# A change to a kernel

A Trainium2 kernel in raw Bass for eight cores. Each change is traced through the code before it is run; then its result is given, and at the end why.

## The inputs

From the reference program:

~~~python
D_MODEL = 2048
BATCH = 2
SEQ = 4096
DEPTH = 1
DEC_BATCH = 8
DEC_SEQ = 64
PAST_LEN = 4096
N_HEADS = 8
HEAD_DIM = 128
ATTN_W = N_HEADS * HEAD_DIM
CONV_CH = D_MODEL - ATTN_W
CONV_WIDTH = 3
IN_COLS = 3 * ATTN_W + 3 * CONV_CH
D_FF = ((8 * D_MODEL + 3 * 256 - 1) // (3 * 256)) * 256
QBLOCK = 128
EPS = 1e-6
def setup_inputs(seed: int = 0) -> dict:
    key = jax.random.key(seed)
    ks = jax.random.split(key, 20)
    f32 = jnp.float32
    nrm = lambda k, shape, s: jax.random.normal(k, shape, f32) * s
    return {
        "x_prompt": nrm(ks[0], (BATCH, SEQ, D_MODEL), 1.0),
        "x_sample": nrm(ks[1], (DEC_BATCH, DEC_SEQ, D_MODEL), 1.0),
        "cache_k": nrm(ks[2], (DEPTH, DEC_BATCH, PAST_LEN, N_HEADS, HEAD_DIM), 1.0),
        "cache_v": nrm(ks[3], (DEPTH, DEC_BATCH, PAST_LEN, N_HEADS, HEAD_DIM), 1.0),
        "state_conv": nrm(ks[4], (DEPTH, DEC_BATCH, CONV_WIDTH - 1, CONV_CH), 1.0),
        "g_norm1": 1.0 + nrm(ks[5], (DEPTH, D_MODEL), 0.01),
        "w_in": nrm(ks[6], (DEPTH, D_MODEL, IN_COLS), D_MODEL ** -0.5),
        "g_q": 1.0 + nrm(ks[7], (DEPTH, HEAD_DIM), 0.01),
        "g_k": 1.0 + nrm(ks[8], (DEPTH, HEAD_DIM), 0.01),
        "conv_w": nrm(ks[9], (DEPTH, CONV_WIDTH, CONV_CH), CONV_WIDTH ** -0.5),
        "g_attn_out": 1.0 + nrm(ks[10], (DEPTH, ATTN_W), 0.01),
        "g_conv_out": 1.0 + nrm(ks[11], (DEPTH, CONV_CH), 0.01),
        "w_out": nrm(ks[12], (DEPTH, D_MODEL, D_MODEL), D_MODEL ** -0.5),
        "g_norm2": 1.0 + nrm(ks[13], (DEPTH, D_MODEL), 0.01),
        "w_gate": nrm(ks[14], (DEPTH, D_MODEL, D_FF), D_MODEL ** -0.5),
        "w_up": nrm(ks[15], (DEPTH, D_MODEL, D_FF), D_MODEL ** -0.5),
        "w_down": nrm(ks[16], (DEPTH, D_FF, D_MODEL), D_FF ** -0.5),
    }
~~~

## The kernel

This version passes the check below. Parts that the changes do not touch are left out, as marked.

~~~python
import contextlib
import numpy as np
import ml_dtypes
import concourse.bass as bass
import concourse.mybir as mybir
from concourse.bass_utils import run_bass_kernel_spmd
F32 = mybir.dt.float32
BF = mybir.dt.bfloat16
AF = mybir.ActivationFunctionType
ALU = mybir.AluOpType
EPS = 1e-6
NEG = -30000.0
D = 2048
DFF = 5632
NOWN = 1088
NCV = 8 * 130 + 64
class Chain:
    def __init__(self, eng, sem):
        self.eng, self.sem, self.n = eng, sem, 0
    def step(self, ins):
        self.n += 1
        ins.then_inc(self.sem, 1)
    def settle(self):
        if self.n:
            self.eng.wait_ge(self.sem, self.n)
def build():
# ... lines 27 to 30 left out
    def dout(name, shape, dt=F32):
        d[name] = nc.dram_tensor(name, list(shape), dt, kind="ExternalOutput").ap()
    def dtmp(name, shape, dt):
        d[name] = nc.dram_tensor(name, list(shape), dt, kind="Internal").ap()
    din("x_ctx", [4096, D]); din("x_own", [1024, D]); din("x_smp", [64, D]); din("ck", [4096, 1024]); din("cv", [4096, 1024])
    din("w_in", [D, 6144]); din("w_out", [D, D]); din("w_gate", [D, DFF]); din("w_up", [D, DFF])
    din("w_down", [DFF, D])
    din("g1bc", [128, D]); din("g2bc", [128, D]); din("gqbc", [128, 128]); din("gkbc", [128, 128])
    din("gaT", [128, 8]); din("gcT", [128, 8]); din("cwT", [128, 24]); din("scT", [128, 16])
    din("ident", [128, 128], BF); din("negT", [128, 128], BF); din("negU", [128, 128], BF)
    din("maskp", [128, 256], BF); din("masks", [128, 1024], BF); din("onesb", [128, 1], BF)
    dout("y_p", [1024, D]); dout("y_s", [64, D]); dout("k_p", [1024, 1024]); dout("v_p", [1024, 1024])
    dout("k_s", [64, 1024]); dout("v_s", [64, 1024]); dout("conv_pT", [128, 16]); dout("conv_sT", [128, 16])
    dtmp("k_keep", [4096, 1024], BF); dtmp("v_keep", [8, 128, 16, 256], BF); dtmp("h_keep", [128, 16, NCV], BF)
    w_in_v = d["w_in"].rearrange("(kc p) n -> p kc n", p=128)
    with contextlib.ExitStack() as es:
        uid = [0]
        def sem(name, stack=None):
            uid[0] += 1
            return (stack or es).enter_context(nc.semaphore(f"{name}_{uid[0]}"))
        def sb(name, shape, dt, stack=None):
            uid[0] += 1
            return (stack or es).enter_context(nc.sbuf_tensor(f"{name}_{uid[0]}", list(shape), dt))
        def ps(name, shape, dt, stack):
            uid[0] += 1
            return stack.enter_context(nc.psum_tensor(f"{name}_{uid[0]}", list(shape), dt))
        identb = sb("identb", [128, 128], BF); negTb = sb("negTb", [128, 128], BF); negUb = sb("negUb", [128, 128], BF)
        maskpb = sb("maskpb", [128, 256], BF); masksb = sb("masksb", [128, 1024], BF); onesb = sb("onesbs", [128, 1], BF)
        gaT = sb("gaTs", [128, 8], F32); gcT = sb("gcTs", [128, 8], F32)
        cwT = sb("cwTs", [128, 24], F32); scT = sb("scTs", [128, 16], F32)
        gqs = sb("gqs", [128, 128], F32); gkb = sb("gkb", [128, 128], F32)
        ssq_a = sb("ssq_a", [128, 9], F32); ssq_c = sb("ssq_c", [128, 9], F32)
        ra = sb("ra", [128, 9], F32); rc = sb("rc", [128, 9], F32)
# ... lines 64 to 83 stand in the diff
            mixA, mixC = mix[:, 0:8, :], mix[:, 8:16, :]
            big = sb("big", [128, 12288], BF, esM)
            with contextlib.ExitStack() as esQ:
# ... lines 87 to 98 stand in the diff
            w.append(t[:, :, :].rearrange("p a b -> p (a b)")[:, 0:8192].rearrange("p (k n) -> p k n", n=512))
# ... lines 100 to 123 stand in the diff
        def rows(bi):
            return 64 if bi == SMP else 128
        def own(bi):
            return bi < SMP and (bi // 2) % 2 == 1
        def out_rows(bi):
# ... lines 129 to 157 stand in the diff
                out_no[bi] = n_o
# ... lines 159 to 164 stand in the diff
                def load_x(bi):
                    if bi >= 2:
                        sp.wait_ge(s_hn, bi - 1)
                    src = d["x_ctx"][bi * 128:(bi + 1) * 128, :] if bi < SMP else d["x_smp"][:, :]
                    sp.dma_start(out=xb[bi % 2][:rows(bi), :], in_=src).then_inc(s_x[bi % 2], 16)
                def store(bi):
                    i2 = bi % 2
# ... lines 172 to 178 stand in the diff
                        sp.wait_ge(s_v, v_of[bi])
                        sp.dma_start(out=vp[i, i2] if bi < SMP else d["v_s"][:, :], in_=v32[r0:r1, :]).then_inc(s_vo, 16)
                    if own(bi) and i2 == 1:
                        i = bi // 4
                        sp.wait_ge(s_hb, hb_of[bi])
                        sp.dma_start(out=d["h_keep"][:, :, i * 130:(i + 1) * 130], in_=hblk[i % 2][:, :, :]).then_inc(s_hs[i % 2], 16)
                    if bi < SMP and i2 == 1:
                        P = bi // 2
                        sp.wait_ge(s_v, v_of[bi])
# ... lines 188 to 241 stand in the diff
                def front(bi):
                    R = rows(bi)
# ... lines 244 to 250 stand in the diff
                    ch.settle()
# ... lines 252 to 262 stand in the diff
                    ch.settle()
                    act.activation(out=rk[i2][:R, o:o + 4], in_=lnk[i2][:R, o:o + 4], func=AF.Exp, scale=-0.5).then_inc(s_rk, 1)
                def values(bi, hf):
                    R = rows(bi)
                    i2 = bi % 2
                    P = bi // 2
                    use = use_of[bi, f"v{hf}"]
                    r0, r1 = out_rows(bi)
                    act.wait_ge(s_mm, use + 1)
# ... lines 272 to 310 stand in the diff
                def norm_x(bi):
                    R = rows(bi)
                    i2 = bi % 2
# ... lines 314 to 395 stand in the diff
        kTh = [sb(f"kTh{i}", [128, 4096], BF, es) for i in range(2)]
        Vh = [sb(f"Vh{i}", [128, 16, 256], BF, es) for i in range(2)]
        kst = [sb(f"kstc{i}", [128, 2, 1024], BF, es) for i in range(2)]
        hTo = sb("hTo", [128, 16, NCV], BF, es)
        flat = hTo[:, :, :].rearrange("p k t -> p (k t)")
        vst = [flat[:, i * 2048:(i + 1) * 2048].rearrange("p (m n) -> p m n", m=2) for i in range(5)]
        kTs = [flat[:, (5 + i) * 2048:(6 + i) * 2048].rearrange("p (a b) -> p a b", b=128) for i in range(2)]
        wc = [big[:, i * 6144:(i + 1) * 6144].rearrange("p (j k n) -> p j k n", j=3, n=128) for i in range(2)]
        c32 = sb("c32", [128, 390], F32, es)
        u32 = [sb(f"u32{i}", [128, 390], F32, es) for i in range(2)]
        t1 = sb("t1", [128, 384], F32, es)
        oc32 = [sb(f"oc32{i}", [128, 384], F32, es) for i in range(2)]
        osqc = sb("osqc", [128, 384], F32, es)
        cacc = sb("cacc", [128, NOWN], F32, es)
        cpT = sb("cpT", [128, 16], F32, es); csT = sb("csT", [128, 16], F32, es)
        ef = [sb(f"ef{i}", [128, 3, 512], BF, es) for i in range(4)]
        tt = [sb(f"tt{i}", [128, 512], BF, es) for i in range(2)]
        lg = [sb(f"lg{i}", [128, 512], BF, es) for i in range(2)]
        rr = [sb(f"rr{i}", [128, 512], BF, es) for i in range(2)]
        wt = [sb(f"wt{i}", [128, 2, 512], BF, es) for i in range(3)]
        o32 = [sb(f"o32{i}", [128, 512], F32, es) for i in range(2)]
        osq = sb("osq", [128, 512], F32, es)
        oacc = sb("oacc", [128, NOWN], F32, es)
        pS = [ps(f"pS{i}", [128, 2, 512], F32, es) for i in range(2)]
        pR = ps("pR", [128, 512], F32, es)
        pO = ps("pO", [128, 512], F32, es)
        pX = [ps(f"pX{i}", [128, 512], F32, es) for i in range(2)]
        pC = [t[:, :].bitcast(BF).rearrange("p (a b) -> p a b", b=128) for t in pX]
        units, seqs = [], []
        for h in range(8):
            for s in range(2):
                top = 8 * s + 7
                for P in range(top, -1, -1):
                    c0 = max(0, P // 2 - 4 * s) * 128
# ... lines 430 to 433 left out
        for P in range(16, -1, -1):
# ... lines 435 to 444 left out
        for it in range(first_smp - 6):
# ... lines 446 to 451 left out
        for it in range(first_smp):
# ... lines 453 to 457 left out
        s_kvl = [[sem("kva0"), sem("kva1")], [sem("kvb0"), sem("kvb1")]]
        s_ck = [sem("ck0"), sem("ck1")]; s_cv = [sem(f"cv{i}") for i in range(5)]
        s_C = sem("C"); s_kTs = [sem("kTsA"), sem("kTsD")]
        s_S = sem("S"); s_E = sem("E"); s_f = sem("f"); s_T = sem("T"); s_L = sem("L"); s_tri = sem("tri"); s_R = sem("R")
        s_w = sem("w"); s_O = sem("O"); s_oc = sem("oc"); s_mx = sem("mx"); s_sq = sem("sq"); s_sum = sem("sum")
        s_hi = sem("hi"); s_M = sem("M"); s_ps = sem("ps")
        s_h = [sem(f"hl{i}") for i in range(3)]; s_wc = [sem("wc0"), sem("wc1")]; s_G = sem("G"); s_c = sem("c32")
        s_u = sem("u"); s_co = sem("co"); s_csq = sem("csq"); s_csum = sem("csum"); s_cs = sem("cs")
        s_out = sem("cvo"); s_ds = sem("dsc")
        release = []
        for c in range(24):
            release += [(s_c, c + 1), (s_u, c + 1), (s_co, c + 1)]
        with nc.Block() as blk:
            @blk.sync
            def _(sp):
                for h in range(8):
                    b = h % 2
                    if h >= 2:
                        sp.wait_ge(s_O, last_of[2 * (h - 2) + 1] + 1)
                    for hf in range(2):
                        sp.dma_start_transpose(out=kTh[b][:, hf * 2048:(hf + 1) * 2048].unsqueeze(1),
                                               in_=d["k_keep"][hf * 2048:(hf + 1) * 2048, h * 128:(h + 1) * 128]
                                               ).then_inc(s_kvl[hf][b], 16)
                        sp.dma_start(out=Vh[b][:, hf * 8:(hf + 1) * 8, :],
                                     in_=d["v_keep"][h, :, hf * 8:(hf + 1) * 8, :]).then_inc(s_kvl[hf][b], 16)
                    if h == 0:
                        for ti, (T0, n) in enumerate(tiles):
                            sp.dma_start(out=hTo[:, :, T0:T0 + n], in_=d["h_keep"][:, :, T0:T0 + n]).then_inc(s_h[ti], 16)
                sp.wait_ge(s_cs, 16)
                sp.dma_start(out=d["conv_pT"][:, :], in_=cpT[:, :]).then_inc(s_out, 16)
                sp.dma_start(out=d["conv_sT"][:, :], in_=csT[:, :]).then_inc(s_out, 16)
                sp.wait_ge(s_out, 32)
            @blk.gpsimd
            def _(pool):
# ... lines 492 to 503 left out
                def load_w(g):
                    if g >= 2:
                        pool.wait_ge(s_G, 9 * (g - 1))
                    for j in order:
                        c0 = 3072 + 1024 * j + g * 128
                        pool.dma_start(out=wc[g % 2][:, j, :, :], in_=w_in_v[:, :, c0:c0 + 128]).then_inc(s_wc[g % 2], 16)
# ... lines 510 to 540 left out
                for it in range(NU + 3):
# ... lines 542 to 550 left out
                    if it == first_smp:
                        for c in range(5):
                            load_values(c)
                        pool.dma_start(out=big[:, 0:8192].rearrange("p (k n) -> p k n", n=512),
                                       in_=d["w_out"].rearrange("(kc p) n -> p kc n", p=128)[:, :, 0:512]).then_inc(s_wo[0], 16)
# ... lines 556 to 564 left out
            def _(pe):
# ... lines 566 to 617 left out
                def output(ui):
                    u = units[ui]; c0 = u['c0']; h = u['h']; P = u['P']; sq = u['seq']; w = wt[ui % 3]
                    pe.wait_ge(s_w, ui + 1)
# ... lines 621 to 642 left out
                def conv(count):
                    for _ in range(count):
                        k, kc = divmod(n_cv[0], 16)
# ... lines 646 to 649 left out
                        if kc == 0:
# ... lines 651 to 654 left out
                            if k >= 2:
                                pe.wait_ge(*release[k - 2])
# ... lines 657 to 684 left out
            def _(act):
                def move_cache(c):
# ... lines 687 to 689 left out
                    act.activation(out=kTs[c % 2][:, 0:8, :], in_=pC[0][:, :, :], func=AF.Copy).then_inc(s_kTs[0], 1)
                for it in range(NU + 4):
                    if it < NU:
                        u = units[it]; c0 = u['c0']
                        act.wait_ge(s_S, it + 1)
                        if it >= 4:
                            act.wait_ge(s_w, it - 3)
                        act.activation(out=ef[it % 4][:, 0:3:2, c0:512],
                                       in_=pS[it % 2][:, :, c0:512], func=AF.Exp).then_inc(s_E, 1)
                    if 0 <= it - 2 < NU:
                        ui = it - 2
                        c0 = units[ui]['c0']
                        act.wait_ge(s_tri, ui + 1)
                        if ui >= 2:
                            act.wait_ge(s_w, ui - 1)
                        act.activation(out=rr[ui % 2][:, c0:512], in_=pR[:, c0:512], func=AF.Exp).then_inc(s_R, 1)
                    if 0 <= it - 1 < NU:
                        ui = it - 1
                        c0 = units[ui]['c0']
                        act.wait_ge(s_T, ui + 1)
                        act.activation(out=lg[ui % 2][:, c0:512], in_=tt[ui % 2][:, c0:512], func=AF.Ln, bias=1.0).then_inc(s_L, 1)
# ... lines 711 to 716 left out
                    for c in range(24):
# ... lines 718 to 723 left out
                        if done[3 * c] == it:
# ... lines 725 to 728 left out
                            act.activation(out=c32[:, :n], in_=pX[(3 * c) % 2][:, :n], func=AF.Copy).then_inc(s_c, 1)
# ... lines 730 to 732 left out
            def _(dve):
                ch = Chain(dve, s_ds)
# ... lines 735 to 745 left out
                def conv_u(c):
                    g, ti = work[c]
                    u, ph = u32[c % 2], pX[(3 * c + 1) % 2]
                    dve.wait_ge(s_c, c + 1)
# ... lines 750 to 752 left out
                    if ti < 2:
                        dve.tensor_tensor(out=u[:, :390], in0=ph[:, :390], in1=c32[:, :390], op=ALU.mult).then_inc(s_u, 1)
# ... lines 755 to 769 left out
                def conv_gate(c):
                    g, ti = work[c]
                    o, pb = oc32[c % 2], pX[(3 * c + 2) % 2]
                    T = blocks_of(c)[0][1]
# ... lines 774 to 785 left out
                for it in range(NU + 4):
                    if it < NU:
                        c0 = units[it]['c0']
# ... lines 789 to 796 left out
                    if 0 <= it - 2 < NU:
                        ui = it - 2
                        c0 = units[ui]['c0']
# ... lines 800 to 851 left out
def stage_tail(nc, d, sb, ps, sem, tr, mix, big, s_wo, ssq_a, ssq_c, lna, lnc, ra, rc):
# ... lines 853 to 856 left out
    with contextlib.ExitStack() as es:
# ... lines 858 to 860 left out
        hn = sb("hnc", [128, D], BF, es)
# ... lines 862 to 864 left out
        rs = [sb(f"rsc{i}", [128, 1], F32, es) for i in range(2)]
# ... lines 866 to 881 left out
        pT = [(as_blocks(pGt[1]), as_blocks(pUt[1]))] * 7 + [(as_blocks(pD[i][:, :]), as_blocks(pD[i + 2][:, :])) for i in range(2)]
# ... lines 883 to 888 left out
        s_rs = sem("rsc"); s_hn = sem("hnc"); s_pT = sem("pTc"); s_hA = sem("hA"); s_hD = sem("hD")
# ... lines 890 to 899 left out
        steps = []
# ... lines 901 to 907 left out
        with nc.Block() as blk:
            @blk.sync
            def _(sp):
                for hf in range(2):
                    cols = slice(hf * 1024, (hf + 1) * 1024)
                    for m, R in mblocks:
                        src = d["x_own"][m * 128:(m + 1) * 128, cols] if m < 8 else d["x_smp"][:, cols]
                        sp.dma_start(out=x1[:R, m, cols], in_=src).then_inc(s_x0[hf][m], 16)
                    if hf == 0:
                        sp.dma_start(out=gb[:], in_=d["g2bc"][:, :]).then_inc(s_g, 16)
                sp.wait_ge(s_hn, 9)
                sp.dma_start(out=x1[64:128, 8, 0:1024], in_=x1[0:64, 8, 1024:2048]).then_inc(s_fold, 16)
                for m in range(8):
                    sp.wait_ge(s_x, (NG - 1) * NDN + 4 * m + 4)
                    sp.dma_start(out=d["y_p"][m * 128:(m + 1) * 128, :], in_=x1[:, m, :]).then_inc(s_y, 16)
                sp.wait_ge(s_x, NG * NDN)
                for hf in range(2):
                    sp.dma_start(out=d["y_s"][:, hf * 1024:(hf + 1) * 1024], in_=x1[hf * 64:hf * 64 + 64, 8, 0:1024]).then_inc(s_y, 16)
                sp.wait_ge(s_y, 160)
            @blk.gpsimd
            def _(pool):
                def load_w(G):
                    wi = G % 2
                    if G >= 2:
                        pool.wait_ge(s_up, (G - 1) * NGU)
                    if G == 1:
                        pool.wait_ge(s_C, NO)
                    pool.dma_start(out=wg[wi][:, :, :], in_=wgv[:, :, G * GW:(G + 1) * GW]).then_inc(s_wg[wi], 16)
                    pool.dma_start(out=wu[wi][:, :, :], in_=wuv[:, :, G * GW:(G + 1) * GW]).then_inc(s_wu[wi], 16)
                def load_wd(G):
                    wi = G % 2
                    if G == 0:
                        pool.wait_ge(s_C, NO)
                    if G >= 2:
                        pool.wait_ge(s_dn, (G - 1) * NDN)
                    pool.dma_start(out=wd[wi][:, :, :], in_=wdv[:, 2 * G:2 * G + 2, :]).then_inc(s_wd[wi], 16)
                pool.memset(ssq_a[64:128, 8:9], 1.0).then_inc(s_one, 1)
                pool.memset(ssq_c[64:128, 8:9], 1.0).then_inc(s_one, 1)
                for nn in range(1, 4):
                    pool.dma_start(out=wo[nn], in_=w_out_v[:, :, nn * 512:(nn + 1) * 512]).then_inc(s_wo[nn], 16)
                load_w(0)
                load_wd(0)
                for G in range(NG):
                    if G + 1 < NG:
                        load_w(G + 1)
                        load_wd(G + 1)
            @blk.tensor
            def _(pe):
                def project(c):
                    m, nn = out[c]
                    R = mblocks[m][1]
                    b = c % 2
                    if m == 0:
                        pe.wait_ge(s_wo[nn], 16)
                    if c >= 2:
                        pe.wait_ge(s_fA, c - 1)
                    for kc in range(8):
                        ins = pe.matmul(pA[b][:R, :], lhsT=mix[:, kc, m * 128:m * 128 + R], rhs=wo[nn][:, kc, :],
                                        start=kc == 0, stop=kc == 7)
                    ins.then_inc(s_A, 1)
                    if c >= 2:
                        pe.wait_ge(s_fC, c - 1)
                    for kc in range(8, 16):
                        ins = pe.matmul(pC[b][:R, :], lhsT=mix[:, kc, m * 128:m * 128 + R], rhs=wo[nn][:, kc, :],
                                        start=kc == 8, stop=kc == 15)
                    ins.then_inc(s_C, 1)
# ... lines 974 to 985 left out
                def gate(G, i, c):
                    f, T0, n = gu[i]
                    b = c % 2
                    wi = G % 2
# ... lines 990 to 1001 left out
                def up(G, i, c):
                    f, T0, n = gu[i]
                    b = c % 2
                    wi = G % 2
# ... lines 1006 to 1016 left out
                for kind, G, i, c in steps:
                    wi = G % 2
# ... lines 1019 to 1023 left out
                    else:
# ... lines 1025 to 1031 left out
                        for f in range(2):
# ... lines 1033 to 1035 left out
                            else:
                                for hf in range(2):
                                    c0 = hf * 1024 + nn * 512
# ... lines 1039 to 1042 left out
            def _(act):
                ch = Chain(act, s_as)
# ... lines 1045 to 1078 left out
            def _(dve):
# ... lines 1080 to 1114 left out
                for kind, G, i, c in steps:
                    wi = G % 2
# ... lines 1117 to 1134 left out
def _consts():
# ... lines 1136 to 1138 left out
    ident = np.eye(128, dtype=np.float32).astype(bf)
    negT = np.where(k >= q, -1.0, 0.0).astype(np.float32).astype(bf)
    negU = np.where(k < q, -1.0, 0.0).astype(np.float32).astype(bf)
    maskp = np.concatenate([np.where(2 * k + m >= 128 + q, NEG, 0.0) for m in range(2)], axis=1).astype(np.float32)
    q64 = np.arange(64)[None, :]
    ms = np.where((k >= q64) | (k >= 64), NEG, 0.0).astype(np.float32)
    masks = np.concatenate([np.tile(ms, (1, 8)), np.full((128, 512), NEG, np.float32)], axis=1)
    return dict(ident=ident, negT=negT, negU=negU, maskp=maskp.astype(bf), masks=masks.astype(bf),
                onesb=np.ones((128, 1), np.float32).astype(bf))
def kernel(x_prompt, x_sample, cache_k, cache_v, state_conv, g_norm1, w_in, g_q, g_k, conv_w,
# ... lines 1149 to 1155 left out
    shared = dict(
# ... lines 1157 to 1159 left out
        gqbc=np.ascontiguousarray(np.broadcast_to(f(g_q)[0][None, :], (128, 128))),
        gkbc=np.ascontiguousarray(np.broadcast_to(f(g_k)[0][None, :], (128, 128))),
        gaT=np.ascontiguousarray(f(g_attn_out)[0].reshape(8, 128).T),
        gcT=np.ascontiguousarray(f(g_conv_out)[0].reshape(8, 128).T),
        cwT=np.ascontiguousarray(f(conv_w)[0].reshape(3, 8, 128).transpose(2, 1, 0).reshape(128, 24)),
# ... lines 1165 to 1177 left out
    R = res.results
# ... lines 1179 to 1193 left out
~~~

## The check

Each version is built for the chip and then run in the instruction-level simulator with its race detector on. The run must end, and the outputs must be finite and agree with the reference within bounds. A version can fail by a data race, a semaphore race, a deadlock, NaN or inf, wrong values, a read of memory that it has not written, or a refusal by the build. The simulator fills memory that was never written with NaN and refuses most reads of bytes that still belong to an earlier tile. The race detector takes semaphore waits and drains, with what follows from them, as order. Queue order serves between TensorE's matmuls and transposes, except in the row-tile case below; on another engine it does not order a compute instruction's write after an earlier compute instruction's read, whatever the distance. It also counts as data races, when nothing orders them, two engines on one PSUM bank and 32-partition quadrant, reads included; two matmuls from different row tiles of one tiling mode into one bank and quadrant; and two Pool instructions in which different Q7 cores both read or both write the same 16 partitions, the cores being counted from each operand's start partition. A wait on an engine's compute instruction covers its earlier compute instructions. Most reads of SBUF or PSUM bytes last written under another tensor's name are refused, padding included.

## Change 1, to the kernel above

~~~diff
--- before.py
+++ after.py
@@ -64,20 +64,8 @@
         lna = sb("lna", [128, 9], F32); lnc = sb("lnc", [128, 9], F32)
         def tr(pe, out, in_):
             return pe.transpose(out=out, in_=in_, identity=identb[:in_.shape[0], :in_.shape[0]])
-        s_c = sem("c0")
-        consts = (("ident", identb), ("negT", negTb), ("negU", negUb), ("maskp", maskpb), ("masks", masksb),
-                  ("onesb", onesb), ("gaT", gaT), ("gcT", gcT), ("cwT", cwT), ("scT", scT),
-                  ("gqbc", gqs), ("gkbc", gkb))
-        with nc.Block() as blk:
-            @blk.sync
-            def _(sp):
-                for nm, t in consts:
-                    sp.dma_start(out=t[:], in_=d[nm][:, :]).then_inc(s_c, 16)
-                sp.wait_ge(s_c, 16 * len(consts))
-            @blk.vector
-            def _(dve):
-                dve.wait_ge(s_c, 16 * len(consts))
-                dve.tensor_scalar(out=gqs[:], in0=gqs[:], scalar1=float(128.0 ** -0.5), scalar2=None, op0=ALU.mult)
+        consts = (("negT", negTb), ("negU", negUb), ("maskp", maskpb), ("masks", masksb), ("onesb", onesb), ("gaT", gaT),
+                  ("gcT", gcT), ("cwT", cwT), ("scT", scT))
         s_wo = [sem(f"wo{i}") for i in range(4)]
         with contextlib.ExitStack() as esM:
             mix = sb("mix", [128, 16, NOWN], BF, esM)
@@ -87,12 +75,12 @@
                 qT = sb("qTc", [128, 8, NOWN], BF, esQ)
                 knew = sb("knew", [128, 8, 128], BF, esQ)
                 vnew = sb("vnew", [128, 1024], BF, esQ)
-                stage_a(nc, d, sb, ps, sem, tr, w_in_v, mixA, mixC, big, qT, knew, vnew, gqs, gkb)
+                stage_a(nc, d, sb, ps, sem, tr, w_in_v, mixA, mixC, big, qT, knew, vnew, gqs, gkb, identb, consts)
                 stage_mix(nc, d, sb, ps, sem, tr, w_in_v, qT, knew, vnew, identb, negTb, negUb, maskpb, masksb, onesb, gaT,
                           mixA, ssq_a, mixC, cwT, scT, gcT, ssq_c, big, s_wo)
             stage_tail(nc, d, sb, ps, sem, tr, mix, big, s_wo, ssq_a, ssq_c, lna, lnc, ra, rc)
     return nc
-def stage_a(nc, d, sb, ps, sem, tr, w_in_v, spare0, spare1, big, qT, knew, vnew, gqs, gkb):
+def stage_a(nc, d, sb, ps, sem, tr, w_in_v, spare0, spare1, big, qT, knew, vnew, gqs, gkb, identb, consts):
     with contextlib.ExitStack() as es:
         w = [big[:, 0:8192].rearrange("p (k n) -> p k n", n=512)] + [sb(f"wA{i}", [128, 16, 512], BF, es) for i in range(1, 4)]
         for t in (spare0, spare1):
@@ -100,24 +88,24 @@
         g1b = big[:, 8192:12288].bitcast(F32)
         xb = [sb(f"xb{i}", [128, D], F32, es) for i in range(2)]
         hn = [sb(f"hn{i}", [128, D], BF, es) for i in range(2)]
-        hnT = [sb(f"hnT{i}", [128, 16, 128], BF, es) for i in range(2)]
+        hnT = [sb(f"hnT{i}", [128, 16, 128], BF, es) for i in range(3)]
         hblk = [sb(f"hblk{i}", [128, 16, 130], BF, es) for i in range(2)]
         ss = [sb(f"ss{i}", [128, 1], F32, es) for i in range(2)]
         lnv = [sb(f"lnv{i}", [128, 1], F32, es) for i in range(2)]
         rs = [sb(f"rs{i}", [128, 1], F32, es) for i in range(2)]
-        ssk = [sb(f"ssk{i}", [128, 16], F32, es) for i in range(2)]
-        lnk = [sb(f"lnk{i}", [128, 16], F32, es) for i in range(2)]
-        rk = [sb(f"rk{i}", [128, 16], F32, es) for i in range(2)]
+        ssk = [sb(f"ssk{i}", [128, 16], F32, es) for i in range(3)]
+        lnk = [sb(f"lnk{i}", [128, 16], F32, es) for i in range(3)]
+        rk = [sb(f"rk{i}", [128, 16], F32, es) for i in range(3)]
         k32 = sb("k32", [128, 1024], F32, es); v32 = sb("v32", [128, 1024], F32, es)
-        kbf = [sb(f"kbf{i}", [128, 1024], BF, es) for i in range(2)]
+        kbf = [sb(f"kbf{i}", [128, 1024], BF, es) for i in range(3)]
         qbf = sb("qbf", [128, 1024], BF, es)
         junk = sb("junk", [128, 512], BF, es)
         vst = [sb(f"vst{i}", [128, 8, 2, 128], BF, es) for i in range(2)]
-        pKV = [ps(f"pKV{i}", [128, 512], F32, es) for i in range(4)]
-        pKT = ps("pKT", [128, 8, 128], BF, es)
-        pQT = ps("pQT", [128, 8, 128], BF, es)
+        pT = ps("pT", [128, 16, 128], BF, es)
+        pKV = [ps(f"pKV{i}", [128, 512], F32, es) for i in range(6)]
         NB = 33
         SMP = 32
+        WAVE = 3
         vd = d["v_keep"].rearrange("h p b c -> p h b c")
         kp = d["k_p"].rearrange("(i p m) n -> i m p n", p=64, m=2)
         vp = d["v_p"].rearrange("(i p m) n -> i m p n", p=64, m=2)
@@ -129,29 +117,34 @@
             return (0, 64) if bi == SMP else (64, 128)
         def queries(bi):
             return bi == SMP or (own(bi) and bi % 2 == 1)
-        s_g = sem("g1"); s_w = [sem(f"w{i}") for i in range(6)]
+        s_g = sem("g1"); s_w = [[sem(f"w{i}a"), sem(f"w{i}b")] for i in range(6)]
         s_x = [sem("xa"), sem("xb")]
-        s_rs = sem("rs"); s_hn = sem("hn"); s_t = [sem("t0"), sem("t1")]; s_hb = sem("hb")
+        s_id = sem("id"); s_gq = sem("gq"); s_gs = sem("gs"); s_cn = sem("cn")
+        s_rs = sem("rs"); s_hn = sem("hn"); s_pT = sem("pT"); s_hT = sem("hT"); s_t = [sem(f"t{i}") for i in range(3)]; s_hb = sem("hb")
         s_mm = sem("mm"); s_rk = sem("rk"); s_kn = sem("kn"); s_v = sem("v"); s_z = sem("znew")
-        s_trk = sem("trk"); s_trq = sem("trq"); s_kT = sem("kT"); s_qT = sem("qT")
+        s_kT = sem("kT"); s_qT = sem("qT")
         s_ko = sem("ko"); s_vo = sem("vo")
-        s_ks = [sem("ks0"), sem("ks1")]; s_vs = [sem("vs0"), sem("vs1")]; s_hs = [sem("hs0"), sem("hs1")]
+        s_ks = [sem(f"ks{i}") for i in range(3)]; s_vs = [sem("vs0"), sem("vs1")]; s_hs = [sem("hs0"), sem("hs1")]
         s_as = sem("as")
         use_of, release = {}, []
         kn_of, v_of, mm_of, q_of, out_no, hb_of = {}, {}, {}, {}, {}, {}
         n_kn = n_v = n_q = n_o = n_hb = 0
+        kinds = ("k0", "k1", "v0", "v1")
+        steps = [(bi, kind) for kind in kinds for bi in range(WAVE)]
+        for bi in range(WAVE, NB):
+            steps += [(bi, kind) for kind in kinds + (("q0", "q1") if queries(bi) else ())]
+        for bi, kind in steps:
+            use_of[bi, kind] = len(release)
+            if kind[0] == "v":
+                n_v += 1
+                release.append((s_v, n_v))
+                v_of[bi] = n_v
+            else:
+                n_kn += 1
+                kn_of[bi, kind] = n_kn
+                release.append((s_kn, n_kn))
+            mm_of[bi] = len(release)
         for bi in range(NB):
-            for kind in ("k0", "k1", "v0", "v1") + (("q0", "q1") if queries(bi) else ()):
-                use_of[bi, kind] = len(release)
-                if kind[0] == "v":
-                    n_v += 1
-                    release.append((s_v, n_v))
-                else:
-                    n_kn += 1
-                    kn_of[bi, kind] = n_kn
-                    release.append((s_kn, n_kn))
-            v_of[bi] = n_v
-            mm_of[bi] = len(release)
             q_of[bi] = n_q
             n_q += queries(bi)
             if own(bi) or bi == SMP:
@@ -159,6 +152,19 @@
                 n_o += 1
             n_hb += own(bi)
             hb_of[bi] = n_hb
+        next_x = {(bi, "k0"): bi + 2 for bi in range(WAVE, NB - 2)}
+        next_x[0, "k1"] = 3
+        next_x[0, "v0"] = 4
+        def turned(eng, bi):
+            if bi < WAVE:
+                eng.wait_ge(s_hT, bi + 1)
+            else:
+                eng.wait_ge(s_t[bi % 3], 16 * (bi // 3))
+        def read(eng, bi):
+            if bi < WAVE:
+                eng.wait_ge(s_pT, bi + 1)
+            else:
+                eng.wait_ge(s_t[bi % 3], 16 * (bi // 3))
         with nc.Block() as blk:
             @blk.sync
             def _(sp):
@@ -172,7 +178,10 @@
                     r0, r1 = out_rows(bi)
                     sp.wait_ge(s_kn, kn_of[bi, "k1"])
                     if bi < SMP:
-                        sp.dma_start(out=d["k_keep"][bi * 128:(bi + 1) * 128, :], in_=kbf[i2][:, :]).then_inc(s_ks[i2], 16)
+                        sp.dma_start(out=d["k_keep"][bi * 128:(bi + 1) * 128, :], in_=kbf[bi % 3][:, :]).then_inc(s_ks[bi % 3], 16)
+                    else:
+                        sp.wait_ge(s_z, 1)
+                        sp.dma_start_transpose(out=knew[:, :, :64], in_=kbf[bi % 3][:64, :]).then_inc(s_kT, 16)
                     if bi in out_no:
                         i = bi // 4
                         sp.dma_start(out=kp[i, i2] if bi < SMP else d["k_s"][:, :], in_=k32[r0:r1, :]).then_inc(s_ko, 16)
@@ -188,54 +197,69 @@
                         sp.dma_start(out=vd[:, :, P, :], in_=vst[P % 2][:, :, :, :].rearrange("p h m c -> p h (m c)")
                                      ).then_inc(s_vs[P % 2], 16)
                     if bi == SMP:
-                        sp.wait_ge(s_t[i2], 16 * (bi // 2 + 1))
-                        sp.dma_start(out=d["h_keep"][:, :, 1040:NCV], in_=hnT[i2][:, :, :64]).then_inc(s_hs[0], 16)
+                        turned(sp, bi)
+                        sp.dma_start(out=d["h_keep"][:, :, 1040:NCV], in_=hnT[bi % 3][:, :, :64]).then_inc(s_hs[0], 16)
+                    if queries(bi):
+                        c0 = (bi // 4) * 128
+                        sp.wait_ge(s_kn, kn_of[bi, "q1"])
+                        sp.dma_start_transpose(out=qT[:, :, c0:c0 + rows(bi)], in_=qbf[:rows(bi), :]).then_inc(s_qT, 16)
                 def turn(bi):
                     R = rows(bi)
-                    i2 = bi % 2
                     sp.wait_ge(s_hn, bi + 1)
-                    if bi >= 2:
-                        sp.wait_ge(s_mm, mm_of[bi - 2])
-                        if own(bi - 2):
-                            sp.wait_ge(s_hb, hb_of[bi - 2])
-                    sp.dma_start_transpose(out=hnT[i2][:, :, :R], in_=hn[i2][:R, :]).then_inc(s_t[i2], 16)
+                    sp.wait_ge(s_mm, mm_of[bi - 3])
+                    if own(bi - 3):
+                        sp.wait_ge(s_hb, hb_of[bi - 3])
+                    sp.dma_start_transpose(out=hnT[bi % 3][:, :, :R], in_=hn[bi % 2][:R, :]).then_inc(s_t[bi % 3], 16)
+                load_x(0)
+                sp.dma_start(out=identb[:, :], in_=d["ident"][:, :]).then_inc(s_id, 16)
                 sp.dma_start(out=g1b[:, :], in_=d["g1bc"][:, :]).then_inc(s_g, 16)
-                load_x(0)
                 load_x(1)
-                turn(0)
+                sp.dma_start(out=gqs[:, :], in_=d["gqbc"][:, :]).then_inc(s_gq, 16)
+                sp.dma_start(out=gkb[:, :], in_=d["gkbc"][:, :]).then_inc(s_gq, 16)
                 load_x(2)
-                for bi in range(NB + 1):
+                load_x(3)
+                load_x(4)
+                for nm, t in consts:
+                    sp.dma_start(out=t[:], in_=d[nm][:, :]).then_inc(s_cn, 16)
+                turn(3)
+                load_x(5)
+                store(0)
+                store(1)
+                for bi in range(WAVE, NB + 1):
                     if bi + 1 < NB:
                         turn(bi + 1)
                     if bi + 3 < NB:
                         load_x(bi + 3)
-                    if bi >= 1:
-                        store(bi - 1)
+                    store(bi - 1)
+                sp.wait_ge(s_cn, 16 * len(consts))
+                sp.wait_ge(s_kT, 16)
+                sp.wait_ge(s_qT, 16 * n_q)
+                for i in range(3):
+                    sp.wait_ge(s_ks[i], 16 * (11 if i < 2 else 10))
                 sp.wait_ge(s_ko, 16 * n_o)
                 sp.wait_ge(s_vo, 16 * n_o)
                 for i2 in range(2):
-                    sp.wait_ge(s_ks[i2], 16 * 16)
                     sp.wait_ge(s_vs[i2], 16 * 8)
                     sp.wait_ge(s_hs[i2], 16 * (5 if i2 == 0 else 4))
             @blk.gpsimd
             def _(pool):
                 for i, c0 in enumerate((1024, 1536, 2048, 2560, 0, 512)):
-                    if i >= 2:
-                        pool.wait_ge(s_w[i - 2], 32)
                     for half in range(2):
+                        if i >= 1:
+                            pool.wait_ge(s_w[i - 1][half], 16)
                         pool.dma_start(out=w[i][:, half * 8:(half + 1) * 8, :],
-                                       in_=w_in_v[:, half * 8:(half + 1) * 8, c0:c0 + 512]).then_inc(s_w[i], 16)
+                                       in_=w_in_v[:, half * 8:(half + 1) * 8, c0:c0 + 512]).then_inc(s_w[i][half], 16)
                 pool.memset(knew[:], 0.0).then_inc(s_z, 1)
                 pool.memset(vnew[:], 0.0).then_inc(s_z, 1)
                 for bi in range(SMP):
                     if own(bi):
                         i, m = bi // 4, bi % 2
-                        pool.wait_ge(s_t[m], 16 * (bi // 2 + 1))
+                        turned(pool, bi)
                         if m == 0 and i >= 2:
                             pool.wait_ge(s_hs[i % 2], 16 * (i // 2))
                             pool.wait_ge(s_mm, mm_of[bi - 7])
                         pool.tensor_copy(out=hblk[i % 2][:, :, :].rearrange("p k (t m) -> p k t m", m=2)[:, :, :, m],
-                                         in_=hnT[m][:, :, 63:128]).then_inc(s_hb, 1)
+                                         in_=hnT[bi % 3][:, :, 63:128]).then_inc(s_hb, 1)
             @blk.scalar
             def _(act):
                 ch = Chain(act, s_as)
@@ -244,7 +268,7 @@
                     i2 = bi % 2
                     act.wait_ge(s_x[i2], 16 * (bi // 2 + 1))
                     if bi >= 2:
-                        act.wait_ge(s_t[i2], 16 * (bi // 2))
+                        read(act, bi - 2)
                     ch.step(act.activation(out=hn[i2][:R, :], in_=xb[i2][:R, :], func=AF.Square, accum_out=ss[i2][:R, :]))
                     ch.settle()
                     ch.step(act.activation(out=lnv[i2][:R, :], in_=ss[i2][:R, :], func=AF.Ln, scale=1.0 / D, bias=EPS))
@@ -252,11 +276,13 @@
                     act.activation(out=rs[i2][:R, :], in_=lnv[i2][:R, :], func=AF.Exp, scale=-0.5).then_inc(s_rs, 1)
                 def head_rstd(bi, kind, o):
                     R = rows(bi)
-                    i2 = bi % 2
+                    i2 = bi % 3
                     use = use_of[bi, kind]
+                    if kind == "k0" and bi >= 3:
+                        act.wait_ge(s_kn, kn_of[bi - 3, "q1" if queries(bi - 3) else "k1"])
                     act.wait_ge(s_mm, use + 1)
                     for h in range(4):
-                        ch.step(act.activation(out=junk[:R, h * 128:(h + 1) * 128], in_=pKV[use % 4][:R, h * 128:(h + 1) * 128],
+                        ch.step(act.activation(out=junk[:R, h * 128:(h + 1) * 128], in_=pKV[use % 6][:R, h * 128:(h + 1) * 128],
                                                func=AF.Square, accum_out=ssk[i2][:R, o + h:o + h + 1]))
                     ch.settle()
                     ch.step(act.activation(out=lnk[i2][:R, o:o + 4], in_=ssk[i2][:R, o:o + 4], func=AF.Ln, scale=1.0 / 128, bias=EPS))
@@ -272,39 +298,26 @@
                     if bi in out_no:
                         if out_no[bi] and hf == 0:
                             act.wait_ge(s_vo, 16 * out_no[bi])
-                        act.activation(out=v32[r0:r1, hf * 512:(hf + 1) * 512], in_=pKV[use % 4][r0:r1, :], func=AF.Copy)
+                        act.activation(out=v32[r0:r1, hf * 512:(hf + 1) * 512], in_=pKV[use % 6][r0:r1, :], func=AF.Copy)
                     if bi == SMP:
                         act.wait_ge(s_z, 2)
-                        act.activation(out=vnew[:R, hf * 512:(hf + 1) * 512], in_=pKV[use % 4][:R, :], func=AF.Copy).then_inc(s_v, 1)
+                        act.activation(out=vnew[:R, hf * 512:(hf + 1) * 512], in_=pKV[use % 6][:R, :], func=AF.Copy).then_inc(s_v, 1)
                     else:
                         if P >= 2 and i2 == 0 and hf == 0:
                             act.wait_ge(s_vs[P % 2], 16 * (P // 2))
                         act.activation(out=vst[P % 2][:, hf * 4:(hf + 1) * 4, i2, :],
-                                       in_=pKV[use % 4][:, :].rearrange("p (h c) -> p h c", c=128), func=AF.Copy).then_inc(s_v, 1)
+                                       in_=pKV[use % 6][:, :].rearrange("p (h c) -> p h c", c=128), func=AF.Copy).then_inc(s_v, 1)
+                at = {"k0": 0, "k1": 4, "q0": 8, "q1": 12}
                 front(0)
                 front(1)
-                for bi in range(NB):
-                    R = rows(bi)
-                    i2 = bi % 2
-                    P = bi // 2
-                    if bi >= 2:
-                        act.wait_ge(s_kn, kn_of[bi - 2, "q1" if queries(bi - 2) else "k1"])
-                    head_rstd(bi, "k0", 0)
-                    if bi + 2 < NB:
-                        front(bi + 2)
-                    head_rstd(bi, "k1", 4)
-                    values(bi, 0)
-                    values(bi, 1)
-                    if queries(bi):
-                        head_rstd(bi, "q0", 8)
-                        head_rstd(bi, "q1", 12)
-                    if bi == SMP:
-                        act.wait_ge(s_trk, 1)
-                        act.activation(out=knew[:, :, :R], in_=pKT[:, :, :R], func=AF.Copy).then_inc(s_kT, 1)
-                    if queries(bi):
-                        c0 = (bi // 4) * 128
-                        act.wait_ge(s_trq, q_of[bi] + 1)
-                        act.activation(out=qT[:, :, c0:c0 + R], in_=pQT[:, :, :R], func=AF.Copy).then_inc(s_qT, 1)
+                front(2)
+                for bi, kind in steps:
+                    if kind[0] == "v":
+                        values(bi, int(kind[1]))
+                    else:
+                        head_rstd(bi, kind, at[kind])
+                    if (bi, kind) in next_x:
+                        front(next_x[bi, kind])
             @blk.vector
             def _(dve):
                 n_rk = [0]
@@ -314,82 +327,87 @@
                     dve.wait_ge(s_rs, bi + 1)
                     dve.scalar_tensor_tensor(out=hn[i2][:R, :], in0=xb[i2][:R, :], scalar=rs[i2][:R, :], in1=g1b[:R, :],
                                              op0=ALU.mult, op1=ALU.mult).then_inc(s_hn, 1)
-                def norm_half(bi, kind, o, dst, hf, r0, r1, g):
-                    i2 = bi % 2
-                    use = use_of[bi, kind]
+                def move_hT(bi):
+                    dve.wait_ge(s_pT, bi + 1)
+                    dve.tensor_copy(out=hnT[bi][:, :, :], in_=pT[:, :, :]).then_inc(s_hT, 1)
+                def norm_half(bi, use, o, dst, hf, r0, r1, g):
                     for h in range(4):
                         c = hf * 512 + h * 128
-                        ins = dve.scalar_tensor_tensor(out=dst[r0:r1, c:c + 128], in0=pKV[use % 4][r0:r1, h * 128:(h + 1) * 128],
-                                                       scalar=rk[i2][r0:r1, o + h:o + h + 1], in1=g[r0:r1, :],
+                        ins = dve.scalar_tensor_tensor(out=dst[r0:r1, c:c + 128], in0=pKV[use % 6][r0:r1, h * 128:(h + 1) * 128],
+                                                       scalar=rk[bi % 3][r0:r1, o + h:o + h + 1], in1=g[r0:r1, :],
                                                        op0=ALU.mult, op1=ALU.mult)
                     return ins
                 def keys(bi, hf):
-                    i2 = bi % 2
+                    use = use_of[bi, f"k{hf}"]
                     n_rk[0] += 1
                     dve.wait_ge(s_rk, n_rk[0])
-                    if bi >= 2 and hf == 0:
-                        dve.wait_ge(s_ks[i2], 16 * (bi // 2))
-                    ins = norm_half(bi, f"k{hf}", 4 * hf, kbf[i2], hf, 0, rows(bi), gkb)
+                    if bi >= 3 and hf == 0:
+                        dve.wait_ge(s_ks[bi % 3], 16 * (bi // 3))
+                    ins = norm_half(bi, use, 4 * hf, kbf[bi % 3], hf, 0, rows(bi), gkb)
                     if bi in out_no:
                         if out_no[bi] and hf == 0:
                             dve.wait_ge(s_ko, 16 * out_no[bi])
-                        ins = norm_half(bi, f"k{hf}", 4 * hf, k32, hf, *out_rows(bi), gkb)
+                        ins = norm_half(bi, use, 4 * hf, k32, hf, *out_rows(bi), gkb)
                     ins.then_inc(s_kn, 1)
+                def scale_queries(bi, hf):
+                    n_rk[0] += 1
+                    dve.wait_ge(s_rk, n_rk[0])
+                    if q_of[bi] >= 1 and hf == 0:
+                        dve.wait_ge(s_qT, 16 * q_of[bi])
+                    norm_half(bi, use_of[bi, f"q{hf}"], 8 + 4 * hf, qbf, hf, 0, rows(bi), gqs).then_inc(s_kn, 1)
                 dve.wait_ge(s_g, 16)
                 norm_x(0)
+                move_hT(0)
                 norm_x(1)
-                for bi in range(NB):
-                    keys(bi, 0)
-                    if bi + 2 < NB:
-                        norm_x(bi + 2)
-                    keys(bi, 1)
-                    if queries(bi):
-                        for hf in range(2):
-                            n_rk[0] += 1
-                            dve.wait_ge(s_rk, n_rk[0])
-                            if q_of[bi] >= 1 and hf == 0:
-                                dve.wait_ge(s_trq, q_of[bi])
-                            norm_half(bi, f"q{hf}", 8 + 4 * hf, qbf, hf, 0, rows(bi), gqs).then_inc(s_kn, 1)
+                move_hT(1)
+                norm_x(2)
+                dve.wait_ge(s_gq, 32)
+                dve.tensor_scalar(out=gqs[:], in0=gqs[:], scalar1=float(128.0 ** -0.5), scalar2=None, op0=ALU.mult).then_inc(s_gs, 1)
+                dve.wait_ge(s_gs, 1)
+                move_hT(2)
+                for bi, kind in steps:
+                    if kind[0] == "k":
+                        keys(bi, int(kind[1]))
+                    elif kind[0] == "q":
+                        scale_queries(bi, int(kind[1]))
+                    if (bi, kind) in next_x:
+                        norm_x(next_x[bi, kind])
             @blk.tensor
             def _(pe):
-                def project(bi, kind, wi, lhs):
+                def transpose_x(bi):
+                    pe.wait_ge(s_hn, bi + 1)
+                    if bi == 0:
+                        pe.wait_ge(s_id, 16)
+                    else:
+                        pe.wait_ge(s_hT, bi)
+                    for kc in range(16):
+                        ins = tr(pe, pT[:, kc, :], hn[bi % 2][:, kc * 128:(kc + 1) * 128])
+                    ins.then_inc(s_pT, 1)
+                def project(bi, kind):
                     R = rows(bi)
                     use = use_of[bi, kind]
-                    if bi == 0 or kind[0] == "q" and q_of[bi] == 0:
-                        pe.wait_ge(s_w[wi], 32)
-                    if use >= 4:
-                        pe.wait_ge(*release[use - 4])
+                    wi = ("k0", "k1", "v0", "v1", "q0", "q1").index(kind)
+                    if kind == "k0":
+                        turned(pe, bi)
+                    if kind == "q0" and bi != SMP:
+                        pe.wait_ge(s_hb, hb_of[bi])
+                    if use >= 6:
+                        pe.wait_ge(*release[use - 6])
                     for kc in range(16):
-                        ins = pe.matmul(pKV[use % 4][:R, :], lhsT=lhs(kc), rhs=w[wi][:, kc, :], start=kc == 0, stop=kc == 15)
+                        if kc % 8 == 0 and (bi == 0 or kind[0] == "q" and q_of[bi] == 0):
+                            pe.wait_ge(s_w[wi][kc // 8], 16)
+                        if kind[0] == "q" and bi != SMP:
+                            lhsT = hblk[(bi // 4) % 2][:, kc, 2:130]
+                        else:
+                            lhsT = hnT[bi % 3][:, kc, :R]
+                        ins = pe.matmul(pKV[use % 6][:R, :], lhsT=lhsT, rhs=w[wi][:, kc, :], start=kc == 0, stop=kc == 15)
                     ins.then_inc(s_mm, 1)
-                for bi in range(NB):
-                    R = rows(bi)
-                    i2 = bi % 2
-                    pe.wait_ge(s_t[i2], 16 * (bi // 2 + 1))
-                    project(bi, "k0", 0, lambda kc: hnT[i2][:, kc, :R])
-                    project(bi, "k1", 1, lambda kc: hnT[i2][:, kc, :R])
-                    project(bi, "v0", 2, lambda kc: hnT[i2][:, kc, :R])
-                    project(bi, "v1", 3, lambda kc: hnT[i2][:, kc, :R])
-                    if bi == SMP:
-                        project(bi, "q0", 4, lambda kc: hnT[i2][:, kc, :R])
-                        project(bi, "q1", 5, lambda kc: hnT[i2][:, kc, :R])
-                    elif queries(bi):
-                        hb = hblk[(bi // 4) % 2]
-                        pe.wait_ge(s_hb, hb_of[bi])
-                        project(bi, "q0", 4, lambda kc: hb[:, kc, 2:130])
-                        project(bi, "q1", 5, lambda kc: hb[:, kc, 2:130])
-                    if bi == SMP:
-                        pe.wait_ge(s_kn, kn_of[bi, "k1"])
-                        for h in range(8):
-                            ins = tr(pe, pKT[:, h, :R], kbf[i2][:R, h * 128:(h + 1) * 128])
-                        ins.then_inc(s_trk, 1)
-                    if queries(bi):
-                        pe.wait_ge(s_kn, kn_of[bi, "q1"])
-                        if q_of[bi] >= 1:
-                            pe.wait_ge(s_qT, q_of[bi])
-                        for h in range(8):
-                            ins = tr(pe, pQT[:, h, :R], qbf[:R, h * 128:(h + 1) * 128])
-                        ins.then_inc(s_trq, 1)
+                transpose_x(0)
+                transpose_x(1)
+                for bi, kind in steps:
+                    if (bi, kind) == (2, "k0"):
+                        transpose_x(2)
+                    project(bi, kind)
 def stage_mix(nc, d, sb, ps, sem, tr, w_in_v, qT, knew, vnew, identb, negTb, negUb, maskpb, masksb, onesb, gaT,
               mixA, ssq_a, mixC, cwT, scT, gcT, ssq_c, big, s_wo):
     with contextlib.ExitStack() as es:
~~~

### Trace

**Step 1. Hunks.**
- Build: the constants block and its barrier go; `consts` becomes nine DMA loads on `s_cn`. `identb` and `consts` are passed on.
- Allocation: `hnT`, `kbf`, `ssk`, `lnk` and `rk` go to three slots. PSUM becomes `pT` [128,16,128] BF plus six `pKV`. `WAVE = 3`.
- Semaphores: `s_w` per half; new `s_id, s_gq, s_gs, s_cn, s_pT, s_hT`; `s_t` and `s_ks` have three each; `s_trk` and `s_trq` go.
- Order: `steps` runs blocks 0..2 kind by kind, then block by block. `next_x`, `turned` and `read` are new.
- SP: transposes to `knew` and `qT`; `turn` starts at block 3; new final waits.
- Pool: per-half weight waits; `hnT[bi % 3]`.
- ACT, DVE, PE: loops over `steps`; PE transposes and DVE copies for blocks 0..2.

**Step 2. Space.** PSUM: `pT` is 16*128*2 = 4096 B, two banks; six `pKV` take six; eight in all. Each transpose writes 256 B, and kc 0..7 fill the first bank exactly, so none crosses.
SBUF bytes: mix 34816, big 24576, qT 17408, knew and vnew 4096, wA 49152, xb 16384, hn 8192, hnT 12288, hblk 8320, k32 and v32 8192, kbf 6144, qbf 2048, junk 1024, vst 8192, statistics 600, constants and vectors 4794. The sum is 206226, against about 208 KiB = 212992. It fits.

**Step 3. Removed barrier: who now waits for each constant?** `identb`: PE waits `s_id` 16 in `transpose_x(0)`. `gqs` and `gkb`: two DMAs on `s_gq`, and DVE waits 32, which needs both. The scaling of `gqs` increments `s_gs`, which DVE waits for before any key or query. The other nine are read only in later blocks; SP waits `16 * len(consts)` before the block ends. Nothing reads early.

**Step 4. Start-up.** SP issues x0, ident, g1, x1, gqs, gkb; then x2 waits `s_hn` 1. ACT `front(2)` waits `s_x[0]` 32 and, through `read(act, 0)`, `s_pT` 1. DVE runs `norm_x(0)`, `move_hT(0)`, `norm_x(1)`, `move_hT(1)`, `norm_x(2)`, then `move_hT(2)`. PE transposes 0 and 1, projects (0,k0) and (1,k0), then transposes 2.
Does `move_hT(2)` hold DVE in a cycle? It needs `s_pT` 3, hence two projections. Uses 0 and 1 have no release wait; they need only weights and `s_hT` 2, already given. No cycle.
`transpose_x(1)` overwrites `pT` after `s_hT` 1, `transpose_x(2)` after 2. The PE-against-DVE bank hazard is ordered both ways.

**Step 5. hn reuse.** `front(3)` writes `hn[1]` after `s_pT` 2; `front(4)` writes `hn[0]` after `s_pT` 3; `front(5)` waits `s_t[0]` 16, the first increment there, from `turn(3)`. `front(6)` waits `s_t[1]` 16 from `turn(4)`. DVE writes the same buffer only after `s_rs`. ACT's `rs` and `lnv` rewrites follow `s_x`, hence `s_hn` of two blocks before, so their earlier readers are done.

**Step 6. Counts in the wave.** Uses 0-2 are k0, 3-5 k1, 6-8 v0, 9-11 v1. `kn_of[(0,"k1")]` = 4; `v_of` = 4, 5, 6; `mm_of` = 10, 11, 12. ACT, DVE and PE all follow `steps`, so `s_rk`, `s_kn`, `s_v` and `s_mm` are incremented in the order assumed. Use 6 waits `s_kn` 1, use 9 `s_kn` 4, use 12 `s_v` 1. Is ACT's square read of a key bank covered by `s_kn`? DVE waited `s_rk` first, so yes. The v32 copy precedes the incrementing ACT copy on one engine and is covered.
`store(1)` writes the pair for P=0 after `s_v` 5, later than both v1 copies, counts 4 and 5.

**Step 7. hnT slots.** `turn(3)` overwrites `hnT[0]` after `s_mm` 10: PE is done with block 0, and PE had waited for the DVE copy. `turn(5)` overwrites `hnT[2]`, waiting `s_mm` 12 and, since block 2 is own, `s_hb` 1, Pool's copy. Middle: `turn(13)` waits `mm_of[10]` and `hb_of[10]`. Last: block 32 is slot 2; transposes 5, 8, ..., 32 number ten, giving 160 = `16 * (32 // 3)`. A later DMA on the same semaphore starts only after the earlier full count, so partial counts cannot mix.

**Step 8. Could SP's new order deadlock?** Block 3 needs `s_ks[0]` 16 from `store(0)`, which follows `turn(3)` (`s_hn` 4, `s_mm` 10) and `load_x(5)` (`s_hn` 4). `norm_x(3)` and `norm_x(4)` precede `keys(3,0)` on DVE. Its `k32` write needs `s_ko` 16 from `store(2)`, after `turn(4)` (`s_hn` 5, `s_mm` 11). All precede it.
In general `keys(bi)` may need `store(bi-1)`, behind `turn(bi+1)`, which needs `norm_x(bi+1)`, placed after `keys(bi-1, 0)`. The preceding store's query transpose needs q1 of block bi-2, also earlier. Pool at block 10 needs the h_keep store in `store(3)` and `mm_of[3]`; both come earlier. Trip 33 only runs `store(32)`. The chain stays acyclic.

**Step 9. kbf, rk, qbf.** `keys(3)` waits one `s_ks[0]` completion; block 32 waits 160 on slot 2, whose stores 2, 5, ..., 29 are ten. The final waits 11, 11, 10 match. `head_rstd` of k0 waits the last `s_kn` of block bi-3 before `rk` is rewritten; that also covers `lnk`'s reader, and `settle` covers `ssk`. `qbf` is rewritten after `16 * q_of[bi]`; one transpose is in flight on `s_qT` at a time, and SP ends at 144 for nine.

**Step 10. New DMA transposes.** The Trainium skill's DMA page requires an SBUF destination, a 2-byte dtype, a partition dim in multiples of 16, 32-byte alignment and an SP or ACT issuer. Sources have 128 or 64 rows. Offsets `c0*2` are multiples of 256; rows of 1088*2 = 2176 B are 68 * 32. The strided 64-column form is already that of `hnT[:, :, :64]`. That page warns of corruption between two transposing streams: all here are issued from SP, one stream. `knew` is memset first, and SP waits `s_z` 1; Pool's earlier `s_hb` increments also put that memset in the past. `s_kT` 16 closes the block.

**Step 11. Weights and Pool.** PE waits `s_w[wi][kc // 8]` at kc 0 and 8 for block 0 and for the first query (block 3). Each semaphore takes one DMA of 16. Pool copies cover all partitions and write interleaved, disjoint elements; `hblk` reuse keeps `s_hs` and `mm_of[bi - 7]`. `hblk` is read by PE after `s_hb`.

**Step 12. Weighing.** No fault was found. The riskiest new access is `turn` overwriting a three-slot `hnT` that DVE, PE and Pool share; `sp.wait_ge(s_mm, mm_of[bi - 3])` with the `s_hb` wait closes it. The `pT` hand-over is closed by `s_pT` and `s_hT`. Some doubt remains over the builder's view of the strided transposes into `qT`. The forecast is a pass.

Verdict before the run: it passes the check (chance of passing: 84 in 100).

### Result

The version passed the check. It also gave the right result on a Trainium2 chip.

## Why change 1 passed

A near version failed with a semaphore race:

~~~text
SemaphoreRace: Pool (I-429) waits for semaphore $105 w0_72 >= 16, which can be met by Pool (I-427) (incremented it to 16) and also by Pool (I-428) (incremented it to 32): on hardware the wait may pass after either.
~~~

From that version to this one:

~~~diff
--- before.py
+++ after.py
@@ -118,5 +118,5 @@
         def queries(bi):
             return bi == SMP or (own(bi) and bi % 2 == 1)
-        s_g = sem("g1"); s_w = [sem(f"w{i}") for i in range(6)]
+        s_g = sem("g1"); s_w = [[sem(f"w{i}a"), sem(f"w{i}b")] for i in range(6)]
         s_x = [sem("xa"), sem("xb")]
         s_id = sem("id"); s_gq = sem("gq"); s_gs = sem("gs"); s_cn = sem("cn")
@@ -247,7 +247,7 @@
                     for half in range(2):
                         if i >= 1:
-                            pool.wait_ge(s_w[i - 1], 16 * (half + 1))
+                            pool.wait_ge(s_w[i - 1][half], 16)
                         pool.dma_start(out=w[i][:, half * 8:(half + 1) * 8, :],
-                                       in_=w_in_v[:, half * 8:(half + 1) * 8, c0:c0 + 512]).then_inc(s_w[i], 16)
+                                       in_=w_in_v[:, half * 8:(half + 1) * 8, c0:c0 + 512]).then_inc(s_w[i][half], 16)
                 pool.memset(knew[:], 0.0).then_inc(s_z, 1)
                 pool.memset(vnew[:], 0.0).then_inc(s_z, 1)
@@ -390,6 +390,4 @@
                     if kind == "k0":
                         turned(pe, bi)
-                    if bi == 0 or kind[0] == "q" and q_of[bi] == 0:
-                        pe.wait_ge(s_w[wi], 32)
                     if kind == "q0" and bi != SMP:
                         pe.wait_ge(s_hb, hb_of[bi])
@@ -397,4 +395,6 @@
                         pe.wait_ge(*release[use - 6])
                     for kc in range(16):
+                        if kc % 8 == 0 and (bi == 0 or kind[0] == "q" and q_of[bi] == 0):
+                            pe.wait_ge(s_w[wi][kc // 8], 16)
                         if kind[0] == "q" and bi != SMP:
                             lhsT = hblk[(bi // 4) % 2][:, kc, 2:130]
~~~

The place that could most easily have broken is the per-half weight load. Pool issues two DMAs per weight block, and does not wait for the first before it issues the second. The Trainium skill's DMA page says that two DMAs in flight on one semaphore can fill each other's count. Here each half has its own semaphore: `s_w = [[sem(f"w{i}a"), sem(f"w{i}b")] for i in range(6)]`. Each receives one increment of 16, so `pool.wait_ge(s_w[i - 1][half], 16)` and PE's `pe.wait_ge(s_w[wi][kc // 8], 16)` can each be met by one DMA only.

The near version kept one semaphore per block and had Pool wait `16 * (half + 1)`. The message says that the wait for `w0_72 >= 16` can be met by I-427 or by I-428. By the printed lines these are the two halves of block 0, the only DMAs that increment that semaphore, and I-429 is the wait before block 1's first half. That Pool wait only paces loads into other buffers, and PE there still waited for 32. A data fault on a chip does not follow from the printed lines (not run). PE's half-by-half wait, new here, guards the matmul reads, so separate semaphores matter to it directly.

Of the other reused semaphores, `s_t`, `s_ks` and `s_qT` admit a later DMA only after the earlier count was waited for; `s_gq` and `s_cn` are waited for only in full.

The trace in hindsight. Step 11 decided it with "Each semaphore takes one DMA of 16", though it spent one line there and did not discuss Pool's own `s_w[i - 1][half]` wait. Steps 7 and 9 closed the same risk for `s_t` and `s_qT`: a later DMA on the same `s_t` semaphore starts only after the earlier full count, and one transpose is in flight on `s_qT` at a time. Step 12 named the `hnT` overwrite as the riskiest access; the near version's failure points to the weight semaphores instead. The doubt over the strided transposes into `qT` is settled: they built, and the result was right in the simulator and on the chip.

To carry over. When a change lets a consumer wait for part of a load made of several DMAs, check that each partial wait has a semaphore that only its own DMAs increment and takes their full count, or that the next DMA on it is issued only after the earlier full count was waited for.
